# A change to a kernel

A Trainium2 kernel in raw Bass. Each change is traced through the code before it is run; then its result is given, and at the end why.

## The inputs

From the reference program:

~~~python
D_MODEL = 1024
BATCH = 1
SEQ = 1024
DEPTH = 1
D_MIX = D_MODEL
D_POOL = D_MIX // 4
POOL_WINDOWS = (2, 4, 8, 16)
N_POOL_GROUPS = len(POOL_WINDOWS)
POOL_GROUP = D_POOL // N_POOL_GROUPS
D_RWKV = D_MIX - D_POOL
HEAD_SIZE = 64
N_RWKV_HEADS = D_RWKV // HEAD_SIZE
D_DECAY_LORA = 64
D_AAA_LORA = 64
D_GATE_LORA = 128
D_RWKV_IN = 3 * D_RWKV + D_DECAY_LORA + D_AAA_LORA + D_GATE_LORA
D_IN = D_POOL + D_RWKV_IN
N_GROUPS = 4
EXPERTS_PER_GROUP = 8
N_EXPERTS = N_GROUPS * EXPERTS_PER_GROUP
TOP_K = 2
D_EXPERT = D_MODEL // 4
ROW_BLOCK = 128
LN_EPS = 1e-5
LNX_EPS = 64e-5
DEEPNORM_ALPHA = (2.0 * DEPTH) ** 0.25
DEEPNORM_BETA = (8.0 * DEPTH) ** -0.25
DEPTH_2 = 2
CTX_LEN = 256
GRID_W = 64
Q_BLOCK = 128
ROPE_THETA = 10000.0
NORM_EPS = 1e-6
N_MIXERS = 2
GQA_HEADS = 16
GQA_KV_HEADS = 4
GQA_GROUP = GQA_HEADS // GQA_KV_HEADS
GQA_HEAD_DIM = 64
GQA_WIDTH = GQA_HEADS * GQA_HEAD_DIM
GQA_KV_WIDTH = GQA_KV_HEADS * GQA_HEAD_DIM
GQA_CTX_COLS = 2 * GQA_KV_WIDTH
def setup_inputs(seed=0):
    out = dict(first_inputs(seed))
    for name, value in second_inputs(seed + 1).items():
        if name != "x":
            out[name + "_2"] = value
    return out
def setup_inputs(seed=0):
    import zlib
    import numpy as np
    out = dict(_drawn_inputs(seed))
    spreads = {}
    factors = {'w_up': 3.086,
     'a0': 4.536,
     'k_k': 4.469,
     'k_a': 3.454,
     'lnx_b': 8.0,
     'ln1_b': 3.837,
     'router_group_b': 7.924,
     'router_expert_b': 8.0,
     'ln2_b': 5.457,
     'ctx_2': 8.0,
     'c_ctx_2': 3.705,
     'l0_b_mod_2': 8.0,
     'l0_norm_2': 8.0,
     'l0_q_norm_2': 8.0,
     'l0_k_norm_2': 8.0,
     'l1_b_mod_2': 8.0,
     'l1_norm_2': 8.0,
     'l1_kv_a_norm_2': 8.0,
     'l1_q_a_norm_2': 8.0,
     'l1_w_q_b_2': 4.369,
     'l1_q_norm_2': 8.0,
     'l1_k_nope_norm_2': 8.0,
     'l1_k_rope_norm_2': 8.0}
    for name, (base, spread) in spreads.items():
        noise = np.random.default_rng([zlib.crc32(name.encode()), seed]).standard_normal(out[name].shape)
        drawn = base * np.exp(spread * noise) if base else spread * noise
        out[name] = __import__('jax').numpy.asarray(drawn.astype(out[name].dtype))
    for name, factor in factors.items():
        out[name] = (out[name] * factor).astype(out[name].dtype)
    return out
~~~

## The kernel

This version passes the check below. Parts that the changes do not touch are left out, as marked.

~~~python
import itertools
import math
from contextlib import ExitStack
import numpy as np
import concourse.bass as bass
from concourse import mybir
F32 = mybir.dt.float32
I32 = mybir.dt.int32
U32 = mybir.dt.uint32
ALU = mybir.AluOpType
ACT = mybir.ActivationFunctionType
AX = mybir.AxisListType.X
P = 128
S = 1024
D = 1024
NT = S // P
ALPHA = 2.0 ** 0.25
CDEC = math.exp(-0.5)
SLOTS = 32
HALVES = 2 * SLOTS
HROWS = 64
SKIP = "skip_entire_dma"
C_ID, C_ONES, C_BLK, C_LOW = 0, 128, 256, 384
# ... lines 24 to 29 stand in the diff
C_IO = C_PR + 32
C_TH = C_IO + 8
C_BI = C_TH + 16
C_NH = C_BI + HALVES + 1
C_N = C_NH + 16
def shape_constants():
    c = np.zeros((P, C_N), np.float32)
    r = np.arange(P)
    c[:, C_ID:C_ID + 128] = np.eye(P)
    c[:, C_ONES:C_ONES + 128] = 1.0
    c[:, C_BLK:C_BLK + 128] = (r[:, None] // 64) == (r[None, :] // 64)
    strict = (r[:, None] < r[None, :]).astype(np.float32)
    incl = (r[:, None] <= r[None, :]).astype(np.float32)
# ... lines 43 to 51 left out
    c[:, C_IP:C_IP + HROWS] = np.arange(HROWS) - HROWS
    c[:, C_SC:C_SC + 1024] = (np.arange(S) % P != 0)[None, :]
    for j in range(2):
        win = np.where(r < 64, (2, 8)[j], (4, 16)[j]).astype(np.float32)
        c[:, C_PW + j] = 1.0 / win
        c[:, C_PR + 16 * j:C_PR + 16 * j + 16] = 1.0 / np.minimum(np.arange(1, 17)[None, :], win[:, None])
# ... lines 58 to 63 stand in the diff
    out = []
    for rot in (64, 32):
        rows = S // 64
        row = np.repeat(np.arange(rows, dtype=np.float32), 64)
        col = np.tile(np.arange(64, dtype=np.float32), rows)
        ax = rot // 2
        inv = np.power(np.float32(10000.0), -np.arange(0, ax, 2, dtype=np.float32) / np.float32(ax)).astype(np.float32)
        ar = row[:, None] * inv[None, :]
        ac = col[:, None] * inv[None, :]
        ang = np.concatenate([ar, ar, ac, ac], axis=-1)
        q = rot // 4
        sn = np.sin(ang)
        sn[:, 0:q] *= -1
        sn[:, 2 * q:3 * q] *= -1
        out.append(np.concatenate([np.cos(ang), sn], axis=-1).astype(np.float32))
    return np.ascontiguousarray(np.concatenate(out, axis=-1))
# ... lines 80 to 82 left out
    def up(self, by=1):
        self.n += by
        return self.sem, by
# ... lines 86 to 92 left out
    def wait_ge(self, sem, value):
        if value > 0 and self.known.get(id(sem), 0) < value:
            self.known[id(sem)] = value
            self.e.wait_ge(sem, value)
class Chip:
    def __init__(self, nc, ctx):
        self.nc, self.ctx, self.made = nc, ctx, {}
        self.pe, self.dve, self.act, self.pool, self.sp = (
            Unit(e) for e in (nc.tensor, nc.vector, nc.scalar, nc.gpsimd, nc.sync))
        self.sb = ctx.enter_context(nc.sbuf_tensor("sb", [P, SBN], F32))
        self.ps = ctx.enter_context(nc.psum_tensor("ps", [P, 4096], F32))
        self.free = [FREE] * 8
    def flag(self, name):
        if name not in self.made:
            self.made[name] = Flag(self.ctx.enter_context(self.nc.semaphore(name)))
        return self.made[name]
    def flags(self, *names):
        return [self.flag(n) for n in names]
    def f(self, off, n, p=P):
        return self.sb[0:p, off:off + n]
    def bank(self, i, n=512):
        return self.ps[:, 512 * i:512 * i + n]
# ... lines 115 to 118 left out
        self.free = [FREE] * 8
def walk(order, *engines):
    for step in order:
        for engine in engines:
            engine(*step)
def bc(ap, axis, n):
    u = ap.unsqueeze(axis)
    shape = list(u.shape)
    shape[axis] = n
    return u.to_broadcast(shape)
# ... lines 129 to 148 left out
def mixers(k, a, dr, c_tok):
# ... lines 150 to 152 left out
    def take(n):
        nonlocal o
        o += n
        return o - n
    xT_o = take(8192)
    w_o = take(2 * 1024)
    wl_o, gu_o = take(768), take(768)
    wd_o, gd_o = take(1024), take(1024)
    zr_o, bT_o, kT_o = take(2048), take(1024), take(1024)
    vt_o, bt_o, kt_o = take(1024), take(1024), take(1024)
    bv_o, vT_o, rm_o, km_o = take(1024), take(1024), take(1024), take(1024)
    raw_o = take(1025)
    t_o = [take(1024) for _ in range(5)]
    y_o, fs_o, sq_o = take(1024), take(1024), take(1024)
    sm_o = take(768)
    at_o = take(16 * 384)
    zb_o = take(1024)
# ... lines 170 to 175 stand in the diff
    wt = [k.f(w_o + 1024 * i, 1024).rearrange("p (k c) -> p k c", k=8) for i in range(2)]
    wl, gu = k.f(wl_o, 768), k.f(gu_o, 768)
    wd, gd = k.f(wd_o, 1024), k.f(gd_o, 1024)
    raw = k.f(raw_o, 1025)
# ... lines 180 to 186 left out
    zr = k.f(zr_o, 2048).rearrange("p (c s t) -> p c s t", c=8, s=2)
# ... lines 188 to 191 left out
    at = k.f(at_o, 16 * 384).rearrange("p (u s t) -> p u s t", u=16, s=3)
# ... lines 193 to 198 left out
    def by_head(x, g):
        return x[:, 8 * g:8 * g + 8, :].rearrange("p (i e) t -> p e i t", e=2)
    def M_(g):
        return k.ps[:, 1024 * g:1024 * g + 1024].rearrange("p (e i t) -> p e i t", e=2, i=8)[:, :, 0:4, :]
# ... lines 203 to 208 stand in the diff
    fsq, sq = k.f(fs_o, 1024), k.f(sq_o, 1024)
    def c8(x):
        return x.rearrange("p (c t) -> p c t", c=8)
    def half_of(h):
        return slice(512 * h, 512 * h + 512)
    par_in, lora_in, poolw_in = k.flags("par_in", "lora_in", "poolw_in")
    x_in = [k.flag(f"x_in{n}") for n in range(8)]
    w_in = [k.flag(f"w_in{n}") for n in range(2)]
    mix_out = k.flag("mix_out")
    turned, projected, summed, product = k.flags("turned", "projected", "summed", "product")
    dve_out, act_out, pool_out = k.flags("dve_out", "act_out", "pool_out")
# ... lines 220 to 225 stand in the diff
    pe, act, dve, pool, sp = k.pe, k.act, k.dve, k.pool, k.sp
    free = k.free
    t = dict(raw=FREE, poolout=FREE, mix=FREE, prep_end=[FREE], scan_end=FREE, groups_end=FREE, fin=FREE, yfree=FREE,
             bv=FREE, rk=FREE, tailturn=FREE, sam=FREE, ym=FREE, Gu=FREE, G=FREE)
# ... lines 230 to 250 left out
    sp.e.dma_start(gu, a["g_up"][0]).then_inc(*lora_in.up(16))
# ... lines 252 to 272 left out
    def fill(f):
        return weave([("ab", c) for c in range(8)], [("tail_turn", f, n) for n in range(4)])
# ... lines 275 to 281 left out
    def prepare(f, steps):
        at_step = {1: ("kk_sum", f, 0), 3: ("kk_sum", f, 1), 4: ("kk_rsqrt", f), 6: ("ctr_scale", f), 8: ("ctr", f), 10: ("ctr_ex", f), 13: ("ctr_kn", f),
                   14: ("exps", f), 17: ("scaled_k", f), 19: ("scaled_b", f), 21: ("zr", f, 0)}
        out = []
        for i in range(24):
            out += steps[0][i:i + 1]
            if i in at_step:
                out.append(at_step[i])
            out += steps[1][i:i + 1] if i < 23 else steps[1][23:]
        return out
    order = [("setup",)] + [("turn", n) for n in range(NT)]
    order += project(0) + [("shift", 0, "wd"), ("tanh",)] + project(1) + [("shift", 1, "gd"), ("sigm",)]
    k_next, r_next = kr(0)
    order += project(2) + [("pool_z", 0), ("pool_sum", 0)] + project(3) + [("pool_mm", 0), ("pool_z", 1), ("pool_sum", 1)]
# ... lines 296 to 302 stand in the diff
            beside = weave(beside + decay(f + 1), k_next + r_next[:8]) + [("kk", f + 1), ("kk_sq", f + 1)]
            order += weave(weave(merges(0), merges(1)), beside)
            order += prepare(f + 1, (scan(f, 0) + scan(f, 1), r_next[8:] + project(9 + 3 * f) + [("shift", 9 + 3 * f, "vT")])) + [("scan_end",)]
        else:
            order += [("ahead", 0)] + weave(weave(merges(0), merges(1)), beside) + [("ahead", 1)]
            order += weave(scan(f, 0) + scan(f, 1), [("out", n, half, kk) for kk in range(7) for n in range(2) for half in range(2)])
            order += [("scan_end",)] + weave(finish(f)[:-1], [("out", 2, half, kk) for half in range(2) for kk in range(7)])
    def pe_program(kind, *x):
# ... lines 311 to 361 left out
        elif kind == "bonus":
            f, half = x
            pe.wait_ge(*t["rk"])
# ... lines 365 to 378 left out
        elif kind == "ab":
            c, = x
            cs = slice(128 * c, 128 * c + 128)
            pe.wait_ge(*t["zr", c // 4])
# ... lines 383 to 452 left out
        elif kind == "scan_r":
# ... lines 454 to 459 left out
            pe.wait_ge(*t["zr", c // 4])
# ... lines 461 to 513 left out
        elif kind == "fin_norm":
# ... lines 515 to 517 left out
            pe.e.matmul(k.bank(4 + half), gu[:, 128 * f:128 * f + 128], gd[:, half_of(half)], start=True, stop=True).then_inc(*product.up())
            t["gate", half] = product.at
    def act_program(kind, *x):
# ... lines 521 to 553 left out
        elif kind == "lora_mm":
            f, half = x
            for tok in t["prep_end"]:
                act.wait_ge(*tok)
            act.wait_ge(*t["lora"])
# ... lines 559 to 564 stand in the diff
            t["sq"] = act_out.at
        elif kind == "kk_rsqrt":
            act.wait_ge(*t["kkn"])
            act.e.activation(T[3], T[3], ACT.Ln).then_inc(*act_out.up())
# ... lines 569 to 640 left out
    def dve_program(kind, *x):
# ... lines 642 to 667 left out
        elif kind == "pool_sum":
# ... lines 669 to 674 left out
            for lv in range((2, 4)[j]):
                dst = bufs[lv]
                dve.e.tensor_copy(dst[:, 0:w], src[:, 0:w])
                dve.e.tensor_tensor(dst[:, w:S], src[:, w:S], src[:, 0:S - w], ALU.add).then_inc(*dve_out.up())
# ... lines 679 to 683 left out
            for half, lv in ((0, (0, 2)[j]), (1, (1, 3)[j])):
# ... lines 685 to 687 left out
                dve.e.tensor_scalar(dif[hs, 16:S], s_[hs, 16:S], k.sb[hs, C_PW + j:C_PW + j + 1], None, ALU.mult).then_inc(*dve_out.up())
                dve.wait_ge(*dve_out.at)
                dve.e.tensor_tensor(dif[hs, :], dif[hs, :], T[0][hs, :], ALU.subtract).then_inc(*dve_out.up())
# ... lines 691 to 721 left out
        elif kind == "ctr":
            fc = fcs[x[0] % 2]
            dve.wait_ge(*t["fcp"])
            dve.e.tensor_tensor(c8(T[4]), c8(T[4]), bc(fc[:, 0:8], 2, 128), ALU.subtract).then_inc(*dve_out.up())
            t["cen"] = dve_out.at
        elif kind == "ctr_ex":
            dve.wait_ge(*t["cen"])
            dve.e.tensor_tensor(T[0], T[4], T[0], ALU.subtract).then_inc(*dve_out.up())
# ... lines 730 to 746 left out
        elif kind == "zr":
# ... lines 748 to 755 left out
            dve.e.tensor_tensor(zr[:, cs, 1, :], c8(rm)[:, cs, :], c8(T[3])[:, cs, :], ALU.mult).then_inc(*dve_out.up())
# ... lines 757 to 888 left out
    def pool_program(kind, *x):
        if kind == "kk":
            if x[0] == 0:
# ... lines 892 to 897 stand in the diff
            pool.e.tensor_copy(fc[:, 0:8], c8(T[4])[:, :, 63])
            pool.e.tensor_tensor(fc[:, 8:16], c8(T[4])[:, :, 127], c8(T[4])[:, :, 63], ALU.subtract).then_inc(*pool_out.up())
            pool.wait_ge(*pool_out.at)
            pool.e.tensor_tensor(fc[:, 8:15], fc[:, 8:15], fc[:, 1:8], ALU.add).then_inc(*pool_out.up())
            t["fcp"] = pool_out.at
        elif kind == "ctr_scale":
            pool.wait_ge(*t["kscale"])
            pool.e.tensor_tensor(km, km, sq, ALU.mult).then_inc(*pool_out.up())
            t["km"] = pool_out.at
        elif kind == "ctr_kn":
# ... lines 908 to 910 left out
            pool.e.tensor_tensor(bT, T[2], T[1], ALU.mult).then_inc(*pool_out.up())
            t["bT0"] = pool_out.at
    def pool_ahead(kind, *x):
        if kind == "merge":
# ... lines 915 to 917 left out
            for level in (0, 1) if lv == 0 else (lv + 1,) if lv < 5 else ():
# ... lines 919 to 921 left out
                pool.e.tensor_tensor(masked_block[level % 2][:, lu, :], zb[g][:, :, 0:64], bc(k.f(C_LV + 64 * level, 64), 1, 8), ALU.mult).then_inc(*pool_out.up())
# ... lines 923 to 931 left out
    def sp_program(kind, *x):
# ... lines 933 to 946 left out
        elif kind == "ahead" and x[0] == 0:
# ... lines 948 to 951 left out
            for half in range(2):
                sp.wait_ge(*t["zr", half])
# ... lines 954 to 963 left out
    ahead = Ahead(k, a, dr, mix=[T[0], T[1], T[3], T[4], wd, sq, km, fsq], xr=[kT, bT], gb=[rm, vT], hT_o=at_o, sm_o=wl_o)
    walk(order, pool_ahead, pe_program, act_program, dve_program, pool_program, sp_program)
    ahead.last = t["fin"]
    ahead.scanned = t["scan_end"]
# ... lines 968 to 986 left out
class Modulation:
    def __init__(self, k, a, dr, ready):
        self.k, self.a, self.dr = k, a, dr
# ... lines 990 to 999 left out
        self.made, self.gathered, self.folded, self.added = k.flags("mod_mm", "mod_part", "mod_fold", "mod_add")
# ... lines 1001 to 1030 left out
    def pe_product(self, i, bank):
# ... lines 1032 to 1038 left out
        ins.then_inc(*self.made.up())
# ... lines 1040 to 1064 left out
        self.k, self.a, self.dr, self.mix, self.xr, self.gb = k, a, dr, mix, xr, gb
# ... lines 1066 to 1076 left out
    def bank(self, n, half):
        return 6 + half if n == 2 else 2 * (n % 2) + half
# ... lines 1079 to 1106 left out
def out_and_norm(k, a, dr, c_tok, ahead):
# ... lines 1108 to 1110 left out
    pe, act, dve, pool, sp = k.pe, k.act, k.dve, k.pool, k.sp
    free = k.free
# ... lines 1113 to 1115 left out
    done, turned, dve_out, pool_out, evac_a, evac_v = k.flags("product", "turned", "dve_out", "pool_out", "evac_a", "evac_v")
# ... lines 1117 to 1125 left out
    order = product(0) + product(1) + product(2) + rows(0)[:2] + rows(1)[:2] + rows(0)[2:] + rows(1)[2:]
# ... lines 1127 to 1131 left out
    made = []
    def pe_program(kind, *x):
        if kind == "product":
            n, half, part = x
            for kk in range(max(4 * part, 0 if n > 2 else 7), 4 * part + 4):
                if kk == 7:
                    pe.wait_ge(*ahead.last)
# ... lines 1139 to 1162 left out
    def act_program(kind, *x):
        if kind == "turn":
            n = x[0]
            act.wait_ge(*ahead.scanned)
            act.wait_ge(*t["hT", n % 2])
            for h in range(2):
                act.wait_ge(*t["turn", h])
                act.e.activation(hT[n % 2][:, 4 * h:4 * h + 4, :], k.bank(4 + h).rearrange("p (j t) -> p j t", j=4), ACT.Copy).then_inc(*evac_a.up())
                free[4 + h] = t["hTready"] = evac_a.at
        elif kind == "modulation":
            made.append(Modulation(k, a, dr, (ahead.scanned, ahead.last)))
    def dve_program(kind, *x):
        if kind == "sum":
            n, half = x
            s = n % 2
            dve.wait_ge(*ahead.scanned)
            dve.wait_ge(*t["x", n])
            dve.wait_ge(*t["hfree", s])
# ... lines 1181 to 1187 left out
        elif kind == "scale":
            s = x[0] % 2
            dve.wait_ge(*t["rstd"])
            dve.e.tensor_scalar(hr[s], hr[s], small[s][:, 12:13], small[s][:, 14:15], ALU.subtract, ALU.mult).then_inc(*dve_out.up())
# ... lines 1192 to 1207 left out
    def pool_program(kind, *x):
        if kind == "scale" and x[0] < NT - 1:
# ... lines 1210 to 1212 left out
            pool.e.tensor_tensor(hr[n % 2], hr[n % 2], gb[1], ALU.add).then_inc(*pool_out.up())
# ... lines 1214 to 1225 left out
def experts(k, a, dr, c_tok, mod, keys):
# ... lines 1227 to 1229 left out
    def take(n):
        nonlocal o
        o += n
        return o - n
    def new(*shape):
        n = 1
        for x in shape:
            n *= x
        v = k.f(take(n), n)
        if len(shape) == 2:
            v = v.rearrange("p (a b) -> p a b", a=shape[0])
        if len(shape) == 3:
            v = v.rearrange("p (a b c) -> p a b c", a=shape[0], b=shape[1])
        return v
    pe, act, dve, pool, sp = k.pe, k.act, k.dve, k.pool, k.sp
    free = k.free
# ... lines 1246 to 1251 stand in the diff
    smal = [k.f(take(32), 32) for _ in range(2)]
    later = take(4096)
    gb_o = take(2048)
    gb = [k.f(gb_o + 1024 * i, 1024) for i in range(2)]
    si = [k.f(take(256), 256) for _ in range(2)]
    hT = [k.f(take(256), 256).rearrange("p (k t) -> p k t", k=2) for _ in range(2)]
# ... lines 1258 to 1260 left out
    xb = [k.f(take(1024), 1024) for _ in range(2)] + [gb[0]]
    lane_o = {0: take(6144)}
    assert o == O_KV, o
    lane_o |= {lane: take(6144) for lane in (2, 1, 3)}
    gate_up = [k.f(lane_o[lane], 4096) for lane in range(4)]
    dw = [k.f(lane_o[lane] + 4096, 2048) for lane in range(4)]
# ... lines 1267 to 1273 stand in the diff
        dve.wait_ge(*route_v.at)
        dve.e.tensor_reduce(mx, v, AX, ALU.max).then_inc(*route_v.up())
        dve.wait_ge(*route_v.at)
        dve.e.tensor_tensor(eq, v, bc(mx, 2, n), ALU.is_equal).then_inc(*route_v.up())
# ... lines 1278 to 1280 left out
        dve.e.tensor_tensor(eq, eq, bc(io8[:, 0:n], 1, 8), ALU.add).then_inc(*route_v.up())
# ... lines 1282 to 1284 left out
        dve.e.tensor_tensor(oh, bc(io8[:, 0:n], 1, 8), bc(ix, 2, n), ALU.is_equal).then_inc(*route_v.up())
# ... lines 1286 to 1292 left out
    cnt, nb, pend, pst = new(32), new(32), new(32), new(32)
    gt, des, be, n_past = new(32, 16), new(8, 2), new(HALVES), new(16)
    le = k.f(gb_o, 32 * HALVES).rearrange("p (b e) -> p b e", b=HALVES)
    fresh = new(HALVES)
    pc = new(16)
    assert o <= O_MOD, o
    past = k.f(later, 16 * (HALVES + 1)).rearrange("p (c b) -> p c b", c=16)
    block = k.f(later + 1040, 16 * HALVES).rearrange("p (c b) -> p c b", c=16)
    place = k.f(later + 2064, 16 * HROWS).rearrange("p (c b) -> p c b", c=16)
    def dve_top_group():
        gm, ohg = dve_first_max(gl, 4)
        dve.wait_ge(*route_v.at)
        dve.e.tensor_tensor(ge, gl, bc(gm, 2, 4), ALU.subtract).then_inc(*route_v.up())
        t_ge = route_v.at
        for g in range(4):
            dve.e.tensor_tensor(f4[:, :, g, :], lg[:, :, 4 + 8 * g:12 + 8 * g], bc(ohg[:, :, g], 2, 8), ALU.mult).then_inc(*route_v.up())
# ... lines 1309 to 1315 left out
    def dve_top_experts():
# ... lines 1317 to 1321 left out
        dve.e.tensor_tensor(ee, m2, m1, ALU.subtract).then_inc(*route_v.up())
        return oh1, oh2, route_v.at
    def dve_one_hots(ohg, ohs):
        for OHk, oh in zip(OH, ohs):
            v = OHk.rearrange("p n (g e) -> p n g e", g=4)
            for g in range(4):
                dve.e.tensor_tensor(v[:, :, g, :], oh, bc(ohg[:, :, g], 2, 8), ALU.mult).then_inc(*route_v.up())
# ... lines 1329 to 1353 left out
    def dve_places(counted):
# ... lines 1355 to 1363 left out
        dve.e.tensor_tensor(gt, bc(cnt, 2, 16), bc(k.f(C_TH, 16), 1, 32), ALU.is_gt).then_inc(*route_v.up())
# ... lines 1365 to 1367 left out
        dve.e.tensor_tensor_scan(pend, k.f(C_ONES, 32), nb, 0.0, ALU.mult, ALU.add).then_inc(*route_v.up())
        dve.wait_ge(*route_v.at)
        dve.e.tensor_tensor(pst, pend, nb, ALU.subtract).then_inc(*route_v.up())
        dve.wait_ge(*route_v.at)
        dve.e.tensor_scalar(pst, pst, float(HROWS), None, ALU.mult).then_inc(*route_v.up())
        dve.wait_ge(*route_v.at)
        dve.e.tensor_tensor(pos, pre, bc(pst, 1, 8), ALU.add).then_inc(*route_v.up())
# ... lines 1375 to 1380 left out
            dve.e.tensor_reduce(des[:, :, j], full, AX, ALU.add).then_inc(*route_v.up())
        dve.wait_ge(*route_v.at)
        dve.e.tensor_copy(desti, des.rearrange("p n j -> p (n j)")).then_inc(*route_v.up())
# ... lines 1384 to 1398 stand in the diff
    def dve_row_hots():
        d16 = des.rearrange("p n j -> p (n j)")
        dve.e.tensor_scalar(pc, d16, 1.0 / HROWS, None, ALU.mult).then_inc(*route_v.up())
        dve.wait_ge(*route_v.at)
        dve.e.tensor_tensor(past, bc(pc, 2, HALVES + 1), bc(k.f(C_BI, HALVES + 1), 1, 16), ALU.is_ge).then_inc(*route_v.up())
        dve.wait_ge(*route_v.at)
# ... lines 1405 to 1411 stand in the diff
        dve.wait_ge(*route_v.at)
        for j in range(2):
            v = block.rearrange("p (n j) b -> p n j b", j=2)[:, :, j, :]
            dve.e.tensor_tensor(v, v, bc(tokv, 2, HALVES), ALU.mult).then_inc(*route_v.up())
        dve.e.tensor_tensor(place, bc(pc, 2, HROWS), bc(k.f(C_IP, HROWS), 1, 16), ALU.is_equal).then_inc(*route_v.up())
        return route_v.at
    def pe_rows(ready):
        pe.wait_ge(*ready)
        pe.wait_ge(*free[2])
        for c in range(16):
            for h in range(2):
                ins = pe.e.matmul(k.bank(2)[64 * h:64 * h + 64, 0:SLOTS], place[:, c, :], block[:, c, SLOTS * h:SLOTS * h + SLOTS],
# ... lines 1424 to 1429 stand in the diff
    t_eexp = act_exp(ee, t_ee)
    t_oh = dve_one_hots(ohg, (oh1, oh2))
    mod.pe_product(0, 3)
# ... lines 1433 to 1447 left out
        mod.act_fetch_bias(i + 2)
    t_turn = pe_rows(t_hots)
    mod.act_gather(2, 5)
# ... lines 1451 to 1457 stand in the diff
    t_wt = dve_weights(t_gexp, t_eexp)
    for i in (2, 3):
        mod.dve_add(i, 3 + i)
        mod.act_store(i)
# ... lines 1462 to 1478 stand in the diff
    for s in range(2):
# ... lines 1480 to 1490 stand in the diff
            if what == "gate_up":
                sp.wait_ge(*t["gu free", lane])
                for dst, view in ((gate_up[lane][:, 0:2048], gv), (gate_up[lane][:, 2048:4096], uv)):
                    sp.e.dma_start(dst, view[bass.ds(e_, 1)].rearrange("o p n -> (o p) n"), bounds_check=SKIP, cond=new_).then_inc(*gu_in[lane].up(16))
                t["gu", s, h] = gu_in[lane].at
            else:
                sp.wait_ge(*t["dw free", lane])
                sp.e.dma_start(dw[lane], dv[bass.ds(e_, 1)].rearrange("o p n -> (o p) n"), bounds_check=SKIP, cond=new_).then_inc(*dw_in[lane].up(16))
# ... lines 1499 to 1509 stand in the diff
        order.append(("gu", s))
        if s == SLOTS - 2:
            order.append(("ahead", 2))
        if s == SLOTS - 1:
            order.append(("ahead", 3))
        if s:
            order.append(("down", s - 1))
        if s == SLOTS - 1:
            order += [("ahead", 6), ("ahead", 4)]
        tail = [("hid", s)] + ([("turn", s + 2)] if s + 2 < SLOTS else [])
        order += tail if s else tail[::-1]
        if s == 2:
            order.append(("ahead", 0))
        if s == SLOTS - 4:
            order += [("mod", s), ("ahead", 1)]
    order += [("ahead", 5), ("down", SLOTS - 1)]
    def pe_program(kind, s):
# ... lines 1527 to 1529 left out
        elif kind == "turn":
            pe.wait_ge(*t["xb", s])
# ... lines 1532 to 1537 left out
        elif kind == "gu":
            pe.wait_ge(*t["gu", s, 0])
            pe.wait_ge(*t["gu", s, 1])
# ... lines 1541 to 1558 left out
        elif kind == "down":
            pe.wait_ge(*t["hTready", b])
            pe.wait_ge(*t["dw", s, 0])
            pe.wait_ge(*t["dw", s, 1])
# ... lines 1563 to 1573 left out
    def act_program(kind, s):
# ... lines 1575 to 1595 left out
        elif kind == "down":
            act.wait_ge(*t["down", 1])
            act.wait_ge(*t["y", b])
            act.e.activation(yo[b][:, 512:1024], k.bank(6), ACT.Copy).then_inc(*evac_a.up())
            free[6] = t["ya", b] = evac_a.at
    def dve_program(kind, s):
# ... lines 1602 to 1613 left out
        elif kind == "down":
            dve.wait_ge(*t["down", 0])
            dve.wait_ge(*t["y", b])
            dve.e.tensor_copy(yo[b][:, 0:512], k.bank(5)).then_inc(*evac_v.up())
            free[5] = t["yv", b] = evac_v.at
    def pool_program(kind, s):
        if kind == "ahead":
            keys.pool_ahead(s)
        elif kind == "turn" and s + NX < SLOTS:
            pool_gather(s + NX)
    def sp_program(kind, s):
        b = s % 2
        if kind == "ahead":
            keys.sp_ahead(s, (t_wt, mod.t["out", 2], mod.t["out", 3]), (t["gu free", 2], t["dw free", 2]))
        elif kind == "gu":
            if s + 2 < SLOTS:
                sp_fetch(s + 2, "gate_up")
# ... lines 1631 to 1644 stand in the diff
    done = [t["gu free", lane] for lane in range(4)] + [t["dw free", lane] for lane in range(4)] + [t["y", 0], t["y", 1]]
    spare = k.f(lane_o[0], 6144)
    ys = [(xb[0], xb[1])] + [(spare[:, 2048 * i:2048 * i + 1024], spare[:, 2048 * i + 1024:2048 * i + 2048]) for i in range(3)]
    return Combine(k, a, dr, desti, wt2, t_wt, [k.f(later + 1024 * i, 1024) for i in range(4)], gb, ys, smal, done)
class Combine:
    def __init__(self, k, a, dr, desti, wt2, t_wt, hx, gb, ys, small, done):
        self.k, self.a, self.dr, self.desti, self.wt2, self.t_wt = k, a, dr, desti, wt2, t_wt
        self.hx, self.gb, self.ys, self.small, self.done = hx, gb, ys, small, done
        self.hv = dr["h"].rearrange("(n p) d -> n p d", p=P)
        self.x1v = dr["x1"].rearrange("(n p) d -> n p d", p=P)
        self.h_in = [k.flag(f"x_in{2 + s}") for s in range(4)]
        self.y_in = [[k.flag(f"y1_in{s}"), k.flag(f"y2_in{s}")] for s in range(4)]
        self.x1_out = [k.flag(f"ew_in{s}") for s in range(4)]
        self.norm_in, self.weighed, self.step, self.rooted = k.flags("lora_in", "y_scaled", "dve_out", "pool_out")
# ... lines 1659 to 1672 left out
    def pool_rows(self, n):
# ... lines 1674 to 1677 left out
        for j in range(2):
            c = 2 * n + j
            pool.e.indirect_dma_start(out=self.ys[s][j], out_offset=None, in_=self.dr["ys"],
                                      in_offset=bass.IndirectOffsetOnAxis(ap=self.desti[:, c:c + 1].bitcast(U32), axis=0)).then_inc(*self.y_in[s][j].up(16))
# ... lines 1682 to 1686 left out
        act.e.activation(y1, y1, ACT.Copy, scale=self.wt2[:, 0, n:n + 1]).then_inc(*self.weighed.up())
# ... lines 1688 to 1713 left out
    def dve_norm(self, n):
        dve, h, small = self.k.dve, self.hx[n % 4], self.small[n % 2]
        dve.wait_ge(*self.norm_in.at)
        dve.e.scalar_tensor_tensor(out=h, in0=h, scalar=small[:, 12:13], in1=self.gb[0], op0=ALU.subtract, op1=ALU.mult).then_inc(*self.step.up())
# ... lines 1718 to 1735 left out
def dve_inv_rms(k, rs, ss, scale, flag):
    k.dve.e.tensor_scalar(rs, ss, scale, 1e-6, ALU.mult, ALU.add).then_inc(*flag.up())
def pool_root(k, rs, flag):
    k.pool.e.tensor_tensor(rs, rs, k.f(C_NH, rs.shape[1]), ALU.pow).then_inc(*flag.up())
class Columns:
    def __init__(self, k, a, dr, l, cols, nw):
        self.k, self.a, self.dr, self.l, self.cols, self.nw = k, a, dr, l, cols, nw
    def load(self, unit, ready=()):
# ... lines 1744 to 1747 left out
        for s in range(2):
            for q in range(2):
                unit.e.dma_start(self.cols[s][:, q, :], self.dr["mod"][l, s, D - D * q:2 * D - D * q].rearrange("(p k) -> p k", k=8)).then_inc(*col_in.up(16))
# ... lines 1751 to 1759 left out
class Feed:
# ... lines 1761 to 1771 left out
    def take(self, key, row, ready):
        self.slot[key] = self.loads % 2
        self.loads += 1
        self.row[key], self.t["x", key] = row, ready
# ... lines 1776 to 1804 left out
    def bank(self, key, h):
        banks = self.own_banks.get(key, self.banks)
        return banks[h % len(banks)]
# ... lines 1808 to 1827 left out
        k.free[b] = self.t["v", key] = self.out_v.at
# ... lines 1829 to 1836 left out
        k.free[b] = self.t["va"[h], key] = self.out_a.at
def pool_rotate(k, x, tmp, sin, H, R, flag):
# ... lines 1839 to 1841 left out
    for b in range(2):
        k.pool.e.tensor_tensor(t5[:, :, :, b, :], x5[:, :, :, 1 - b, :], bc(s4[:, :, b, :], 1, H), ALU.mult).then_inc(*flag.up())
# ... lines 1844 to 1893 left out
        k, nk, bank = self.k, self.pairs[g][2], self.turn_bank(u, other)
# ... lines 1895 to 1902 left out
        k, xs, bank = self.k, self.part(g, u), self.turn_bank(u, other)
# ... lines 1904 to 1909 left out
        k, xs, bank = self.k, self.part(g, u), self.turn_bank(u, other)
# ... lines 1911 to 1927 left out
class Keys:
    def __init__(self, k, a, dr):
        self.k, self.a, self.dr = k, a, dr
        o = O_KV
        def new(n):
            nonlocal o
            o += n
            return k.f(o - n, n)
        self.xb = [new(1024), new(1024)]
# ... lines 1937 to 1963 left out
        sp, a = self.k.sp, self.a
# ... lines 1965 to 2003 left out
def gqa(k, a, dr, c_tok, keys, comb, mod, m, ahead):
    pe, act, dve, pool, sp = k.pe, k.act, k.dve, k.pool, k.sp
    free = k.free
# ... lines 2007 to 2097 left out
    def pe_keys(kind, i=None):
# ... lines 2099 to 2123 left out
    def act_keys(kind, i=None):
# ... lines 2125 to 2154 left out
    def dve_keys(kind, i=None):
# ... lines 2156 to 2178 left out
        elif kind == "kscale":
# ... lines 2180 to 2182 left out
            dve.e.tensor_tensor(heads4(kb(i)), heads4(k.bank(i % 2)[:, 0:256]), bc(rs[:, 0:4], 2, 64), ALU.mult).then_inc(*normed.up())
            t["ksrc"] = normed.at
            dve.wait_ge(*normed.at)
            dve.e.tensor_tensor(heads4(kb(i)), heads4(kb(i)), bc(kn, 1, 4), ALU.mult).then_inc(*normed.up())
            t["k", i] = normed.at
        elif kind == "kadd":
            dve.wait_ge(*t["krot"])
            dve.e.tensor_tensor(heads4(kb(i)), heads4(kb(i)), bc(rope[:, i - CTX, 0:64], 1, 4), ALU.mult).then_inc(*normed.up())
# ... lines 2191 to 2197 left out
    def pool_keys(kind, i=None):
# ... lines 2199 to 2212 left out
    def sp_keys(kind, i=None):
# ... lines 2214 to 2219 left out
        elif kind == "weights" and i == 5:
            sp.wait_ge(*mod.t["out", 4])
            sp.wait_ge(*mod.t["out", 5])
            for s in range(2):
                sp.e.dma_start(gates[s], dr["mod"][0, s, 2 * D:3 * D].partition_broadcast(P)).then_inc(*gates_in.up(16))
# ... lines 2225 to 2316 left out
    def dealt(todo, count, bursts):
# ... lines 2318 to 2321 left out
        for kind, first in zip(kinds, takes):
# ... lines 2323 to 2332 left out
        out, place, last, group, done = [[] for _ in range(count)], 0, -1, -1, 0.0
        for step, kind, first in zip(steps, kinds, takes):
            if kind == "hold":
                place = min(place + 1, count - 1)
            elif kind in cost:
# ... lines 2338 to 2341 left out
                last = place
# ... lines 2343 to 2503 left out
    def dve_program(kind, *x):
# ... lines 2505 to 2526 left out
        elif kind == "qTe":
            n, aa = x
            dve.wait_ge(*t["qturn"])
            last = 8 * n - 1 if aa else 8 * n - 5
            if last >= 0:
                dve.wait_ge(*st.t["scored", last])
# ... lines 2533 to 2560 left out
        elif kind == "qscale":
            dve.wait_ge(*t["qroot"])
            dve.e.tensor_tensor(q3, q3, bc(rs, 2, 64), ALU.mult).then_inc(*normed.up())
            t["qscaled"] = normed.at
        elif kind == "qnorm":
# ... lines 2566 to 2568 left out
            dve.e.tensor_tensor(q3, q3, bc(qn, 1, 16), ALU.mult).then_inc(*normed.up())
            t["q", n] = feed.junk_free = normed.at
        elif kind == "qcos":
            n = x[0]
            dve.wait_ge(*t["qrot"])
            dve.e.tensor_tensor(q3, q3, bc(rope[:, n - CTX, 0:64], 1, 16), ALU.mult).then_inc(*normed.up())
# ... lines 2575 to 2589 left out
    def pool_program(kind, *x):
# ... lines 2591 to 2594 left out
        elif kind == "consume":
# ... lines 2596 to 2599 left out
            pool.e.tensor_tensor(v, v, bc(rin[:, 8 * h:8 * h + 8], 2, 64), ALU.mult).then_inc(*rooted.up())
# ... lines 2601 to 2633 left out
class Latent:
    def __init__(self, k, a, dr):
        self.k = k
        def at(o, n, p=P):
# ... lines 2638 to 2643 left out
        xb, hT = [at(o, 1024), at(o + 1024, 1024)], at(o + 2048, 1024)
# ... lines 2645 to 2666 left out
        self.res, self.yo = [at(o, 1024), at(o + 1024, 1024)], [at(o + 2048, 1024), at(o + 3072, 1024)]
# ... lines 2668 to 2695 left out
def latents(k, a, dr, m, mod):
    pe, act, dve, pool, sp = k.pe, k.act, k.dve, k.pool, k.sp
    free = k.free
# ... lines 2699 to 2713 left out
    def order(i):
# ... lines 2715 to 2731 left out
    def pe_latents(kind, i=None):
# ... lines 2733 to 2783 left out
    def act_latents(kind, i=None):
# ... lines 2785 to 2815 left out
    def dve_latents(kind, i=None):
# ... lines 2817 to 2849 left out
        elif kind == "krscale":
            d3 = kr[:, i:i + 1, :]
            dve.wait_ge(*t["root"])
            dve.e.tensor_tensor(d3, one(k.bank(0)[:, 256:288]), bc(rs[:, 1:2], 2, 32), ALU.mult).then_inc(*normed.up())
            free[0] = normed.at
            dve.wait_ge(*normed.at)
            dve.e.tensor_tensor(d3, d3, bc(krn, 1, 1), ALU.mult).then_inc(*normed.up())
            t["kr"] = t["sq"] = normed.at
        elif kind == "kradd":
            d3 = kr[:, i:i + 1, :]
            dve.wait_ge(*t["krrot"])
            dve.e.tensor_tensor(d3, d3, bc(rope[:, i - CTX, 0:32], 1, 1), ALU.mult).then_inc(*normed.up())
# ... lines 2862 to 2876 left out
    def pool_latents(kind, i=None):
        if kind == "mean":
            feed.pool_root(i)
        elif kind in ("kvsquare", "krsquare", "qasquare"):
# ... lines 2881 to 2888 left out
    def sp_latents(kind, i=None):
# ... lines 2890 to 2907 left out
        elif kind == "weights2":
            sp.wait_ge(*product.at)
            sp.e.dma_start(m.gate, dr["mod"][1, 0, 2 * D:3 * D].partition_broadcast(P)).then_inc(*m.gates_in.up(16))
# ... lines 2911 to 2914 left out
    m.order = order
    return pe_latents, act_latents, dve_latents, pool_latents, sp_latents
def mla(k, a, dr, out, m, programs):
    pe, act, dve, pool, sp = k.pe, k.act, k.dve, k.pool, k.sp
    free = k.free
# ... lines 2920 to 2922 left out
    qn, knn, rs, ss, mx, rsum, rin, res, yo = m.qn, m.knn, m.rs, m.ss, m.mx, m.rsum, m.rin, m.res, m.yo
# ... lines 2924 to 3061 left out
        elif (b, x) in ((0, 0), (0, 1)):
# ... lines 3063 to 3124 left out
    def dve_program(kind, *x):
# ... lines 3126 to 3144 left out
        elif kind == "kscale":
# ... lines 3146 to 3150 left out
            dve.e.tensor_tensor(dst, key_source(c)[:, :, 0:64], bc(r8_, 2, 64), ALU.mult).then_inc(*keyed.up())
            free[2 * (c % 2)] = free[2 * (c % 2) + 1] = keyed.at
            dve.wait_ge(*keyed.at)
            dve.e.tensor_tensor(dst, dst, bc(knn, 1, 8), ALU.mult).then_inc(*keyed.up())
# ... lines 3155 to 3168 left out
        elif kind == "qscale":
            dve.wait_ge(*t["qroot"])
            dve.e.tensor_tensor(q8, q8, bc(rs[:, 0:8], 2, 96), ALU.mult).then_inc(*normed.up())
            t["qscaled"] = normed.at
        elif kind == "qnorm":
            dve.wait_ge(*t["qscaled"])
            dve.wait_ge(*t_qn)
            dve.e.tensor_tensor(q8, q8, bc(qn, 1, 8), ALU.mult).then_inc(*normed.up())
            t["qnormed"] = normed.at
        elif kind == "qadd":
# ... lines 3179 to 3181 left out
            dve.e.tensor_tensor(qr, qr, bc(rope[:, n, 0:32], 1, 8), ALU.mult).then_inc(*normed.up())
# ... lines 3183 to 3204 left out
    def pool_program(kind, *x):
# ... lines 3206 to 3210 left out
        elif kind == "kscale":
# ... lines 3212 to 3216 left out
            pool.e.tensor_copy(k8s[c % 2][:, :, 64:96], bc(kr[:, c, :], 1, 8)).then_inc(*krooted.up())
# ... lines 3218 to 3227 left out
        elif kind == "consume":
# ... lines 3229 to 3232 left out
            pool.e.tensor_tensor(v, v, bc(rin[:, 8 * (n % 2):8 * (n % 2) + 8], 2, 64), ALU.mult).then_inc(*rooted.up())
# ... lines 3234 to 3246 left out
        at = {(0, 0): [("qturn", hh, n, 1)], (0, 1): [("qTe", hh, n, 1)]}
# ... lines 3248 to 3300 left out
        free[0] = free[1] = free[2] = free[3] = free[4] = st.t["exp", 4 * NT - 1, 1]
        free[6], free[7] = st.free6, st.free7
# ... lines 3303 to 3324 left out
    def dve_out(kind, i):
        if kind == "gTe":
            dve_program(kind, 1, i)
        elif kind == "tile":
            s = i % 2
            dve.wait_ge(*gates_in.at)
            for half in range(2):
# ... lines 3332 to 3334 left out
                dve.e.tensor_tensor(yo[s][:, hs], k.bank(2 * s + half), gate[:, hs], ALU.mult).then_inc(*normed.up())
# ... lines 3336 to 3338 left out
                dve.e.tensor_tensor(yo[s][:, hs], yo[s][:, hs], res[s][:, hs], ALU.add).then_inc(*normed.up())
# ... lines 3340 to 3343 left out
    def sp_out(kind, i):
        if kind == "tile":
            s = i % 2
            for half in range(2):
                hs = slice(512 * half, 512 * half + 512)
                sp.wait_ge(*t["sum", half])
                sp.e.dma_start(ov[i][:, hs], yo[s][:, hs]).then_inc(*out_st[s].up(16))
# ... lines 3351 to 3367 left out
    dr = {}
    for name, shape in (("mix", [8, P, S]), ("h", [S, D]), ("ys", [HALVES * HROWS, D]), ("x1", [S, D]), ("x2", [S, D]),
                        ("ctx1", [256, D]), ("mod", [2, 2, 3 * D])):
        dr[name] = nc.dram_tensor("d_" + name, shape, F32).ap()
# ... lines 3372 to 3375 left out
        ahead = mixers(k, a, dr, const_in.at)
# ... lines 3377 to 3381 left out
        ahead = latents(k, a, dr, m, mod)
# ... lines 3383 to 3402 left out
~~~

## The check

Each version is built for the chip and then run in the instruction-level simulator with its race detector on. The run must end, and the outputs must be finite and agree with the reference within bounds. A version can fail by a data race, a semaphore race, a deadlock, NaN or inf, wrong values, a read of memory that it has not written, or a refusal by the build. The simulator fills memory that was never written with NaN and refuses most reads of bytes that still belong to an earlier tile.

## Change 1, to the kernel above

~~~diff
--- before.py
+++ after.py
@@ -24,6 +24,7 @@
 C_MA = 512
 C_LV = 1024
 C_IP = C_LV + 448
+C_PO = C_IP + HROWS
 C_SC = C_LV + 7 * 128
 C_PW = C_SC + 1024
 C_PR = C_PW + 2
@@ -58,6 +59,7 @@
     c[:, C_IO:C_IO + 8] = np.arange(8)
     c[:, C_TH:C_TH + 16] = float(HROWS) * np.arange(16)
     c[:, C_BI:C_BI + HALVES + 1] = np.arange(HALVES + 1)
+    c[:, C_PO:C_PO + HALVES] = np.concatenate([np.arange(SLOTS), np.arange(HALVES - 1, SLOTS - 1, -1)])
     c[:, C_NH:C_NH + 16] = -0.5
     return c
 def rope_tables():
@@ -170,6 +172,7 @@
     tt_o = take(2048)
     T_o, ms_o, mk_o = take(1024), take(1024), take(1024)
     z2_o, tc_o = take(1024), take(1024)
+    zero_o = take(256)
     assert o <= SBN, o
     xT = k.f(xT_o, 8192).rearrange("p (k t) -> p k t", k=8)
     xs = k.f(at_o, 8192).rearrange("p (n d) -> p n d", n=8)
@@ -203,6 +206,7 @@
     def E_(g):
         return k.ps[:, 1024 * g:1024 * g + 1024].rearrange("p (e i t) -> p e i t", e=2, i=8)[:, :, 4:8, :]
     halves = (slice(0, 64), slice(64, 128))
+    zero = k.f(zero_o, 256)
     rhs_s, sa_s = k.f(sm_o, 128), k.f(sm_o + 128, 128)
     G = [k.f(sm_o + 256, 128), k.f(sm_o + 384, 128)]
     Gs = [k.f(sm_o + 512, 128), k.f(sm_o + 640, 128)]
@@ -220,6 +224,7 @@
     shifted, evac_v, evac_a = k.flags("shifted", "evac_v", "evac_a")
     scan_mm, scan_v, scan_p = k.flags("scan_mm", "scan_v", "scan_p")
     masked = k.flag("masked")
+    cleared = k.flag("cleared")
     order_w = [20, 21, 0, 1] + [x for f in range(6) for x in (8 + f, 2 + f, 14 + f)]
     wv = a["w_in"][0].rearrange("(p k) n -> p k n", k=8)
     xv = a["x"].rearrange("b (n p) d -> b n p d", p=P)[0]
@@ -296,7 +301,7 @@
     order += k_next + [("pool_mm", 1)] + weave(r_next, decay(0) + [("kk", 0), ("kk_sq", 0)])
     order += prepare(0, ([], project(6) + [("shift", 6, "vT")]))
     for f in range(6):
-        order += [("zr", f, 1)] + fill(f) + [("rk", f)]
+        order += [("zr", f, 1)] + fill(f) + [("rk", f)] + ([("clear",)] if f == 1 else [])
         beside = (finish(f - 1) if f else []) + tail(f)
         if f < 5:
             k_next, r_next = kr(f + 1)
@@ -559,6 +564,9 @@
             act.e.activation(T[0][:, half_of(half)], k.bank(4), ACT.Sigmoid, bias=pc[:, 20 + f:21 + f])
             act.e.activation(T[1][:, half_of(half)], k.bank(5), ACT.Sigmoid, bias=pc[:, 26 + f:27 + f]).then_inc(*act_out.up())
             free[4] = free[5] = t["sigs"] = act_out.at
+        elif kind == "clear":
+            act.wait_ge(*t["zero"])
+            act.e.dma_start(dr["ys"].rearrange("(p r) (q c) -> p (r q) c", p=P, c=256), bc(zero, 1, HALVES * HROWS * D // (256 * P))).then_inc(*cleared.up(16))
         elif kind == "kk_sq":
             act.wait_ge(*t["kk"])
             act.e.activation(sq, T[2], ACT.Square).then_inc(*act_out.up())
@@ -892,6 +900,8 @@
                 pool.wait_ge(*t["xturn", 1])
                 pool.e.memset(TT[:, :, 0:64], 0.0).then_inc(*pool_out.up())
                 t["below"] = pool_out.at
+                pool.e.memset(zero, 0.0).then_inc(*pool_out.up())
+                t["zero"] = pool_out.at
         elif kind == "decay":
             fc = fcs[x[0] % 2]
             pool.wait_ge(*t["cs"])
@@ -1246,6 +1256,7 @@
     desti = new(16).bitcast(I32)
     beI = new(HALVES).bitcast(I32)
     freshI = new(HALVES).bitcast(I32)
+    liveI = new(HALVES).bitcast(I32)
     rowI = new(SLOTS).bitcast(I32)
     wt2 = new(2, 8)
     tokf, tokv = new(8), new(8)
@@ -1267,7 +1278,7 @@
     gu_of = [w.rearrange("p (g k n) -> p k g n", g=2, k=8) for w in gate_up]
     io8 = k.f(C_IO, 8)
     route_v, route_a, route_p, route_mm = k.flags("dve_out", "act_out", "pool_out", "product")
-    pool.e.iota(tokf.bitcast(I32), pattern=[[P, 8]], base=0, channel_multiplier=1).then_inc(*route_p.up())
+    pool.e.iota(tokf.bitcast(I32), pattern=[[P, 8]], base=1, channel_multiplier=1).then_inc(*route_p.up())
     t_tok = route_p.at
     def dve_first_max(v, n):
         mx, eq, ix, oh = new(8), new(8, n), new(8), new(8, n)
@@ -1384,15 +1395,18 @@
         return route_v.at
     def dve_experts():
         dve.e.memset(fresh, 1.0)
-        dve.e.tensor_tensor(le, bc(pend, 1, HALVES), bc(k.f(C_BI, HALVES), 2, 32), ALU.is_le).then_inc(*route_v.up())
+        dve.e.tensor_tensor(le, bc(pend, 1, HALVES), bc(k.f(C_PO, HALVES), 2, 32), ALU.is_le).then_inc(*route_v.up())
         dve.wait_ge(*route_v.at)
         dve.e.tensor_reduce(be, le, AX, ALU.add).then_inc(*route_v.up())
+        dve.wait_ge(*route_v.at)
+        dve.e.tensor_scalar(liveI, be, 32.0, None, ALU.is_lt).then_inc(*route_v.up())
         dve.wait_ge(*route_v.at)
         dve.e.tensor_scalar(be, be, 31.0, None, ALU.min).then_inc(*route_v.up())
         dve.wait_ge(*route_v.at)
         of_lane, fresh_of = (x.rearrange("p (l q) -> p l q", l=4) for x in (be, fresh))
         dve.e.tensor_copy(beI, be)
-        dve.e.tensor_tensor(fresh_of[:, :, 1:], of_lane[:, :, 1:], of_lane[:, :, :-1], ALU.is_gt).then_inc(*route_v.up())
+        dve.e.tensor_scalar(fresh[:, 0:1], be[:, 0:1], 0.0, None, ALU.is_gt)
+        dve.e.tensor_tensor(fresh_of[:, :, 1:], of_lane[:, :, 1:], of_lane[:, :, :-1], ALU.not_equal).then_inc(*route_v.up())
         dve.wait_ge(*route_v.at)
         dve.e.tensor_copy(freshI, fresh).then_inc(*route_v.up())
         return route_v.at
@@ -1405,7 +1419,9 @@
         dve.e.tensor_reduce(n_past, past, AX, ALU.add).then_inc(*route_v.up())
         dve.wait_ge(*route_v.at)
         dve.e.scalar_tensor_tensor(out=pc, in0=n_past, scalar=-float(HROWS), in1=d16, op0=ALU.mult, op1=ALU.add).then_inc(*route_v.up())
-        dve.e.tensor_tensor(block, past[:, :, 0:HALVES], past[:, :, 1:HALVES + 1], ALU.subtract).then_inc(*route_v.up())
+        dve.e.tensor_scalar(n_past, n_past, 1.0, None, ALU.subtract).then_inc(*route_v.up())
+        dve.wait_ge(*route_v.at)
+        dve.e.tensor_tensor(block, bc(n_past, 2, HALVES), bc(k.f(C_PO, HALVES), 1, 16), ALU.is_equal).then_inc(*route_v.up())
         dve.wait_ge(*route_v.at)
         dve.wait_ge(*t_tok)
         dve.e.tensor_copy(tokv, tokf.bitcast(I32)).then_inc(*route_v.up())
@@ -1424,6 +1440,21 @@
                                   start=c == 0, stop=c == 15, skip_group_check=True)
         ins.then_inc(*route_mm.up())
         return route_mm.at
+    gv = a["exp_gate"][0].rearrange("e (p k) n -> e p (k n)", k=8)
+    uv = a["exp_up"][0].rearrange("e (p k) n -> e p (k n)", k=8)
+    dv = a["exp_down"][0].rearrange("e (p k) n -> e p (k n)", k=2)
+    gu_in = [k.flag(f"ew_in{lane}") for lane in range(4)]
+    dw_in = [k.flag(f"ed_in{lane}") for lane in range(4)]
+    t, t_routed = {}, free[4]
+    def sp_first():
+        sp.wait_ge(*t_routed)
+        for lane, e in ((0, 0), (2, 31)):
+            sp.e.dma_start(gate_up[lane][:, 0:2048], gv[e]).then_inc(*gu_in[lane].up(16))
+            sp.e.dma_start(gate_up[lane][:, 2048:4096], uv[e]).then_inc(*gu_in[lane].up(16))
+            sp.e.dma_start(dw[lane], dv[e]).then_inc(*dw_in[lane].up(16))
+            t["gu", 0, lane // 2] = t["gu free", lane] = gu_in[lane].at
+            t["dw", 0, lane // 2] = t["dw free", lane] = dw_in[lane].at
+    sp_first()
     ohg, t_ge = dve_top_group()
     t_gexp = act_exp(ge, t_ge)
     oh1, oh2, t_ee = dve_top_experts()
@@ -1451,7 +1482,7 @@
     mod.pe_fold(2, 5)
     mod.pe_product(3, 6)
     dve.wait_ge(*t_turn)
-    dve.e.tensor_copy(rowI, k.bank(2)[:, 0:SLOTS]).then_inc(*route_v.up())
+    dve.e.tensor_scalar(rowI, k.bank(2)[:, 0:SLOTS], 1.0, None, ALU.subtract).then_inc(*route_v.up())
     t_rows = free[2] = free[0] = free[1] = route_v.at
     mod.act_gather(3, 6)
     mod.pe_fold(3, 6)
@@ -1462,17 +1493,12 @@
         mod.act_fetch_bias(i + 2)
     xT = [k.f(later + 1024 * i, 1024).rearrange("p (k t) -> p k t", k=8) for i in range(2)]
     yo = [k.f(later + 2048 + 1024 * i, 1024) for i in range(2)]
-    gv = a["exp_gate"][0].rearrange("e (p k) n -> e p (k n)", k=8)
-    uv = a["exp_up"][0].rearrange("e (p k) n -> e p (k n)", k=8)
-    dv = a["exp_down"][0].rearrange("e (p k) n -> e p (k n)", k=2)
     ysv = dr["ys"].rearrange("(b r) d -> b r d", r=HROWS)
-    gu_in = [k.flag(f"ew_in{lane}") for lane in range(4)]
-    dw_in = [k.flag(f"ed_in{lane}") for lane in range(4)]
     xg_in = [k.flag(f"xg_in{s}") for s in range(NX)]
     ys_out = k.flags("h_out0", "h_out1")
+    cleared = k.flag("cleared")
     turned, product, evac_v, evac_a, hidden = k.flags("turned", "product", "evac_v", "evac_a", "masked")
-    t = {}
-    for lane in range(4):
+    for lane in (1, 3):
         t["gu free", lane] = t["dw free", lane] = FREE
     for s in range(NX):
         t["xfree", s] = FREE
@@ -1480,11 +1506,15 @@
         t["xT", s] = t["hT", s] = t["y", s] = t["si", s] = FREE
     def lane_of(s, h):
         return 2 * h + s % 2
+    def column(s, h):
+        return 16 * lane_of(s, h) + s // 2
     def piece(s, h):
-        return 16 * lane_of(s, h) + s // 2
+        return 95 - column(s, h) if h else column(s, h)
     def sp_fetch(s, what):
         for h in range(2):
-            lane, b = lane_of(s, h), piece(s, h)
+            if (s, h) == (0, 1):
+                continue
+            lane, b = lane_of(s, h), column(s, h)
             sp.wait_ge(*t_be)
             e_ = sp.e.value_load(beI[0:1, b:b + 1], min_val=0, max_val=31)
             new_ = sp.e.value_load(freshI[0:1, b:b + 1], min_val=0, max_val=1)
@@ -1499,11 +1529,12 @@
                 t["dw", s, h] = dw_in[lane].at
     def pool_gather(s):
         x = s % NX
-        q = piece(s, 0)
+        q = column(s, 0)
         pool.wait_ge(*t_rows)
         pool.wait_ge(*t["xfree", x])
+        pool.wait_ge(*t_clear)
         pool.e.indirect_dma_start(out=xb[x], out_offset=None, in_=dr["h"],
-                                  in_offset=bass.IndirectOffsetOnAxis(ap=rowI[:, q:q + 1].bitcast(U32), axis=0)).then_inc(*xg_in[x].up(16))
+                                  in_offset=bass.IndirectOffsetOnAxis(ap=rowI[:, q:q + 1].bitcast(U32), axis=0), bounds_check=S - 1, oob_is_err=False).then_inc(*xg_in[x].up(16))
         t["xb", s] = xg_in[x].at
     order = [("turn", 0), ("turn", 1)]
     for s in range(SLOTS):
@@ -1631,14 +1662,20 @@
         elif kind == "down":
             if s + 2 < SLOTS:
                 sp_fetch(s + 2, "down")
+            sp.wait_ge(*cleared.at)
             sp.wait_ge(*t["yv", b])
             sp.wait_ge(*t["ya", b])
             for h in range(2):
-                sp.e.dma_start(ysv[piece(s, h)], yo[b][64 * h:64 * h + 64, :]).then_inc(*ys_out[b].up(16))
+                live = sp.e.value_load(liveI[0:1, column(s, h):column(s, h) + 1], min_val=0, max_val=1)
+                sp.e.dma_start(ysv[piece(s, h)], yo[b][64 * h:64 * h + 64, :], bounds_check=SKIP, cond=live).then_inc(*ys_out[b].up(16))
             t["y", b] = ys_out[b].at
     for s in range(2):
         sp_fetch(s, "gate_up")
         sp_fetch(s, "down")
+    pool.wait_ge(*t_rows)
+    for x in xb:
+        pool.e.memset(x, 0.0).then_inc(*route_p.up())
+    t_clear = route_p.at
     for s in range(NX):
         pool_gather(s)
     walk(order, pe_program, act_program, dve_program, pool_program, sp_program)
~~~

### Trace

1. Hunks in order.
- `C_PO = C_IP + HROWS`: a new 64-column constant row.
- `shape_constants`: fills it with 0..31, then 63..32.
- `mixers`: `zero_o = take(256)`, view `zero`, flag `cleared`, step `("clear",)` at f == 1. An ACT-queue DMA writes `dr["ys"]`, and a Pool memset fills `zero`.
- `experts`: new `liveI`, 64 columns; iota base 0 becomes 1.
- `dve_experts`: `le` compares with C_PO; `liveI` is made; `fresh[:, 0:1]` is set; `is_gt` becomes `not_equal`.
- `dve_row_hots`: `block` comes from `n_past - 1 == C_PO`.
- `sp_first`: early loads of expert 0 into lane 0 and expert 31 into lane 2, after `t_routed = free[4]`.
- `rowI` is the bank 2 value minus 1.
- `column` is split from `piece`; (0,1) is skipped in `sp_fetch`.
- Gathers get a bound, `xb` is memset, and stores get `cond=live` plus a wait on `cleared`.

2. Constants. C_LV = 1024 and C_IP = 1472, so C_PO = 1536 and its end is 1600. C_SC = 1024 + 896 = 1920. The level masks are read as `C_LV + 64 * level`, 64 wide, and seven blocks of that width end at 1472. No overlap shows, and C_N stays 3083.

3. Mixers space, in words. The printed takes are 8192, 2048, 1536, 2048, 4096, 3072, 4096, 1025, 5120, 3072, 768, 6144, 1024, 2048, 3072, 2048, a total of 49409. With C_N that is 52492, and with 256 more it is 52748 words, or 210992 bytes. The Trainium skill gives about 208 KiB usable, 212992 bytes. About 2000 bytes remain. The start value and SBN are left out, so this stays narrow but unrefuted.

4. The clear DMA. 64 * 64 * 1024 / (256 * 128) = 128, so the source is [128, 128, 256] with a zero step in the middle. The destination has 32 rows per partition and q = 4, giving (r q) = 128 with step 256, since 1024 = 4 * 256. The shapes match. A repeated source is allowed by the skill's DMA page; only a repeated destination is not. Per engine there are about 1024 descriptors, below 65535. Writer: `pool.e.memset(zero, 0.0).then_inc(*pool_out.up())`. Reader: `act.wait_ge(*t["zero"])`. Closed.

5. Does the clear race with the ys stores? Each `down` has `sp.wait_ge(*cleared.at)` before its stores. The flag is the same object by name, holding 16, so only the full count passes. Closed for DRAM. Is `zero` overwritten while the DMA reads it? It lies at about word 52492 or above; the printed expert lanes end far below. The modulation buffers past O_MOD are left out, so nothing printed overlaps it.

6. Expert space. `liveI` takes 64 words ahead of `smal`, `later`, `gb`, and later comes `assert o == O_KV, o`. Does the exact assert break? That depends on whether o is a running sum from a fixed start. The start value (1227-1229), O_KV, and the three lines between `hT` and `xb` are left out. If they do not re-anchor o, the sum is 64 too large and the build stops. This cannot be decided from print and stays an open risk.

7. Pieces. Rows total 2048, so 31 full pieces plus 32 partial ones give 63 at most, and piece 63 is always dead. C_PO column 32 holds piece 63: `le` sums to 32, live is 0, and min makes it 31. Column 0 is piece 0. `piece(s, 1) = 95 - column`: column 32 gives 63, column 47 gives 48, column 63 gives 32, which equals C_PO. Middle trip s = 10: columns 5 and 37, pieces 5 and 58. Last trip s = 31: columns 31 and 63, pieces 31 and 32. All 64 pieces are covered once.

8. Freshness. Lane 2 descends, so its expert numbers fall; `not_equal` handles that where `is_gt` would not. Column 0 reloads when `be > 0`, else preloaded expert 0 is right. The column 32 fetch is skipped by `(s, h) == (0, 1)`, and its expert is 31, which `sp_first` loaded. Column 33 compares with column 32, so the held weights agree. Dictionary keys `("gu", 0, 1)` and `("dw", 0, 1)` are set in `sp_first`. The lane 0 reload waits for `t["gu free", 0] = gu_in[0].at`, the full preload count of 32. Closed.

9. DVE order in `dve_experts`. `liveI` reads `be` after a wait, and a wait precedes the min. `fresh[:, 0:1]` writes after the memset, with several completed DVE operations between. The next instruction writes columns 1 and up in each lane, disjoint from it. `freshI` follows a wait on the later one. SP reads `liveI` after `t_be`. Closed.

10. `dve_row_hots`. `past` counts b in 0..64 with d/64 >= b; d = 130 gives 3, so `n_past - 1` = 2, the piece. `pc` = 130 - 3 * 64 = -62, which matches C_IP (arange minus 64): index 2. The right `pc` needs the old `n_past`. The next instruction rewrites `n_past` in place with no wait. Is that a hazard? It is a write after read on one engine with no wait between; the skill's stale-data case is read after write, which does not settle this one. `pc` was queued first and overlaps nothing written there. The `block` build waits for the new `n_past`. Closed but for that unwaited rewrite.

11. Row numbers. A filled row gives token + 1, from 1 to 1024; an empty one gives 0, then -1. Bitcast to U32 this exceeds 1023 and `oob_is_err=False` drops it. The untouched `xb` partition holds either 0.0 or an earlier token row, both finite. `pool_gather` waits for `t_clear`, so the memset is ordered first. The memset waits for `t_rows`, the wait the old gather used for the same bytes. Rows 64..127 of rowI column q are block column 32 + q, equal to `column(s, 1)`. Closed.

12. Dead stores. `cond=live` skips ys rows that no `desti` names, and the clear has written them anyway. The completion count under SKIP is what the weight loads already rely on in `new_`.

13. `sp_first`. Before, the first lane write followed `t_be`; now `sp_first` issues it ahead of that. Lane 0 and lane 2 lie on either side of O_KV, near the mixers' `wd`, `bT`, `kT`, reused by `ahead` as mix and `xr` tiles. Might a last h store or product still read them? Turn 7 writes `free[4]` at the evacuation, which follows the last product and normalisation, but whether `t_routed` still holds that count is not shown. The h stores' waits (1214-1225) are left out. The order of those stores against the preload is not shown; no printed line proves a race.

14. Weighing. First met would be space in step 3, then a refusal from the exact assert in step 6, then the race in step 13. All three rest on left-out lines. Everything printed about pieces, freshness, bounds and waits agrees. The riskiest new access is the early load into lanes 0 and 2. The forecast is a pass, with much doubt left.

Verdict before the run: it passes the check (chance of passing: 57 in 100).

### Result

The version failed with a data race.

~~~text
RaceCondition: Single-core race (core 0)
WRITE(sb) without proper synchronization with prior op READ(sb) that updates cleared to 16, but this WRITE only waited on cleared >= 0. The prior op is SDMA packets on HWDGE queue of Activation (qActDynamicHW) engines 0,1,2,3,4,5,6,7,8,9,10,11,12,13,14,15 (#0 on engine 0).
Prior Instruction I-1903 : ACT DMACopy out=[dt.float32@d_ys_set:[[256, 16384], [1, 1], [1, 256]]] in=[dt.float32@sb_set+52709:[[53000, 128], [0, 128], [1, 256]]] queue=qActDynamicHW mode=Copy oob_is_err=True cce_op=AluOpType.bypass single_packet=False ant_dge_precooked=False  update:S[cleared]+=16
Current Instruction I-8285 : DVE Memset out=[dt.float32@sb_set+52726:[[53000, 128], [1, 256]]] mode=Const constant=0 
~~~

## Trying a fix

The message has two owners: I-1903, the ACT-queue DMA that reads `zero` at words 52709 to 52964 and raises `cleared` to 16, and I-8285, a DVE memset of words 52726 to 52981. They share 52726 to 52964. Step 5 set this aside because nothing printed overlaps it. The memset's line is not printed; it is likely in a later stage that reuses the top of `sb`. The change put `zero_o = take(256)` there and launched an asynchronous reader, whose only printed wait is `sp.wait_ge(*cleared.at)` in `down`. That protects `dr["ys"]` from SP's stores and orders no DVE write; the message reports `cleared >= 0`. The repair must order every later writer of these words after the read. The end of `mixers` does so for all four issuing units, wherever the left-out reuse stands; a wait in `experts` might come too late.

~~~diff
--- before.py
+++ after.py
@@ -976,4 +976,6 @@
     ahead.last = t["fin"]
     ahead.scanned = t["scan_end"]
+    for unit in (act, dve, pool, sp):
+        unit.wait_ge(*cleared.at)
     return ahead
 O_LG = O_P1
~~~

The walk has already emitted the clear, so `cleared.at` holds 16, and the DMA depends only on the Pool memset; waiting adds no cycle. ACT, DVE, Pool and SP then reach later stages only after `zero` has been read, which covers their engine writes and the DMAs they issue. No space or count changes. The wait also precedes any later read of `dr["ys"]`. The remaining doubt is a second race, chiefly the early lane loads of `sp_first`. Chance of passing: 80 in 100.

The patched version passed the check.

The pass confirms that the first race is gone and shows no second one; the patched version was not run on a chip. The patch cures the fault but orders more than the message asks: ACT, DVE, Pool and SP all wait at the end of `mixers`, though the message names only a DVE write. Whether another unit also writes those words before it is otherwise ordered rests on left-out lines. The statement above that the wait in `down` orders no DVE write is too broad: a DVE instruction behind `dve.wait_ge(*t["y", b])`, once that count is a `ys_out` count, is ordered after the clear through SP. The race report shows that the memset had no such ordering. The DMA also depends on more than the Pool memset, since ACT must first reach it in program order; the new waits still add no cycle, because all of that work stands before them. That the memset stands in a later stage was a guess, marked likely, which the pass fits.

## Why change 1 failed

The deciding rule is that an engine may rewrite a DMA's source only when the write is ordered after the DMA's completion, for instance by a wait for its full count, its own or another unit's. The message applies it to the words of `zero`, and the Trainium skill's DMA page says that only the full 16 means that all data landed. Before the change `mixers` took no `zero` and had no tile in those words, so the later write needed no such wait.

The harm on a chip is unclear (not run). This memset writes 0 over words that already hold 0, so the named pair cannot change what the DMA reads. Before the patch, nothing printed ordered after the DMA a nonzero write to those words that a later stage makes before the first waits on the `ys` stores. However, the DMA is issued at f == 1, far ahead of them.

The trace in hindsight. Step 5 went wrong. It asked the right question, "Is `zero` overwritten while the DMA reads it?", but closed it with "nothing printed overlaps it", which is an absence and not an ordering. It rightly kept the SP wait to the DRAM side (`Closed for DRAM`), but it looked for no wait on `cleared` in the later writers of `zero`. Step 14 then carried the gap on with "Everything printed about pieces, freshness, bounds and waits agrees" and left this race out of its list of doubts.

The printed code gave the warning. `zero_o` is the last printed take of `mixers`, in memory that later phases may reuse. The counts handed on, `ahead.last = t["fin"]` and `ahead.scanned = t["scan_end"]`, do not include `cleared`. Issue on the ACT queue does not imply completion.

Step 13 looked for a race in the early weight loads. The patched version has those unchanged, as it has the allocations of steps 3 and 6, so those doubts did not fail the check. For step 3, the message shows a row of 53000 words, and `zero` ends inside it. The recounts of pieces, freshness and `n_past` stand.

To carry over. When a change adds a long DMA that reads a scratch buffer, check that every later engine write of those bytes is ordered after the DMA's full count, directly or through another wait; a wait that protects the destination need not do that. Where a phase hands the next a set of ready counts, check that the new DMA's count is in it or has been waited for before the handover, or else that the later writers are ordered after it in another way.
